# A change to a kernel

A Trainium2 kernel in raw Bass. Each change is traced through the code before it is run; then its result is given, and at the end why.

## The inputs

From the reference program:

~~~python
D_MODEL = 2048
BATCH = 1
SEQ = 256
DEPTH = 1
HEAD_DIM = 128
N_HEADS = D_MODEL // HEAD_DIM
N_HEADS_SB = N_HEADS // 2
N_HEADS_DIL = N_HEADS - N_HEADS_SB
D_SB = N_HEADS_SB * HEAD_DIM
D_DIL = N_HEADS_DIL * HEAD_DIM
QKV_WIDTH = 3 * (D_SB + D_DIL)
DILATED_BRANCHES = ((128, 1), (512, 4), (2048, 16))
QUERY_BLOCK = 128
D_FF = 5504
CONV_WIDTH = 3
ROPE_THETA = 10000.0
RMS_EPS = 1e-6
MIX_WIDTH = D_MODEL
LRU_WIDTH = MIX_WIDTH // 2
GMLP_WIDTH = MIX_WIDTH - LRU_WIDTH
IN_WIDTH = 2 * LRU_WIDTH + 2 * GMLP_WIDTH
LRU_HEADS = 8
LRU_HEAD_DIM = LRU_WIDTH // LRU_HEADS
CONV_WIDTH_2 = 4
CONV_LEFT = 2
LRU_C = 8.0
GMLP_HEADS = 8
GMLP_HEAD_DIM = GMLP_WIDTH // GMLP_HEADS
CHUNK = 128
PEER_HEADS = 8
PEER_KEYS = 128
PEER_EXPERTS = PEER_KEYS * PEER_KEYS
PEER_TOPK = 16
PEER_QDIM = 256
PEER_HALF = PEER_QDIM // 2
PEER_BLOCK = 128
EPS = 1e-6
_drawn_inputs = setup_inputs
def setup_inputs(seed=0):
    out = dict(first_inputs(seed))
    for name, value in second_inputs(seed + 1).items():
        if name != "x":
            out[name + "_2"] = value
    return out
def setup_inputs(seed=0):
    import zlib
    import numpy as np
    out = dict(_drawn_inputs(seed))
    spreads = {}
    factors = {'mix_norm_g_2': 3.428,
     'lru_b_a_2': 32.302,
     'lru_b_x_2': 8.0,
     'gmlp_ln_g_2': 35.243,
     'gmlp_ln_b_2': 38.586,
     'ffn_norm_g_2': 30.168,
     'final_norm_g_2': 8.019,
     'conv_b_2': 2.908,
     'gmlp_b_s_2': 3.747}
    for name, (base, spread) in spreads.items():
        noise = np.random.default_rng([zlib.crc32(name.encode()), seed]).standard_normal(out[name].shape)
        drawn = base * np.exp(spread * noise) if base else spread * noise
        out[name] = __import__('jax').numpy.asarray(drawn.astype(out[name].dtype))
    for name, factor in factors.items():
        out[name] = (out[name] * factor).astype(out[name].dtype)
    return out
~~~

## The kernel

This version passes the check below. Parts that the changes do not touch are left out, as marked.

~~~python
import concourse.bass as bass
from concourse import mybir
import numpy as np
F32 = mybir.dt.float32
F32R = mybir.dt.float32r
U32 = mybir.dt.uint32
F16 = mybir.dt.float16
ALU = mybir.AluOpType
ACT = mybir.ActivationFunctionType
AX = mybir.AxisListType
D = 2048
T = 256
TS = 42
TD = T - TS
# ... lines 15 to 23 left out
RANGES = [(0, 43), (43, 86), (86, 128)]
NI = 43
# ... lines 26 to 44 left out
for _a, _b in RANGES:
# ... lines 46 to 55 left out
LO_COUNT, _n = [], {True: 0, False: 0}
for _u in range(NP // 2):
    _n[on_pool(_u)] += 1
    LO_COUNT.append((_n[False], _n[True]))
UPQ, QQ = 4, 2
GROUPS = 128 // TS
GP = GROUPS * TS
ROWS = -(-128 // GROUPS)
NROW = 2 * ROWS
PLACES = [P_U[r] + 4 + 10 * k for r in (1, 2) for k in range((16, 15)[r - 1])]
PLACES += [P_VV[r] + (12, 3, 3)[r] + int((3.0, 3.2, 3.4)[r] * k) for r in range(3) for k in range((52, 51, 39)[r])]
SLOT = {p - P_U[0]: k for k, p in enumerate(sorted(PLACES))}
assert len(SLOT) == 2 * NROW + 1
def half(tb):
    return slice(tb * 128, (tb + 1) * 128)
def quarter(fb):
    return slice(fb * 512, (fb + 1) * 512)
ATT = 16 * 8
class Mat:
    def __init__(self, at, name, kb, n=KC):
        self.hl = at(name, kb, [128, 2, n, T], F32R)
        self.h, self.l = self.hl[:, 0, :, :], self.hl[:, 1, :, :]
def build(nc, A, out):
    sems = {}
    def S(name):
        if name not in sems:
            sems[name] = nc.alloc_semaphore("s_" + name)
        return sems[name]
    def at(name, kb, shape, dt=F32):
        return nc.alloc_sbuf_tensor_at(name, shape, dt, offset=BASE + int(kb * KB))
    RA, RB, RC = 78, 110, 142
    x = at("x", 0, [128, 2, D])
    raw = [at(f"raw{i}", 16 + 8 * i, [128, 4, 512]) for i in range(NR)]
# ... lines 89 to 94 stand in the diff
    lv = at("lv", 74.625, [128, 96])
    lz = at("lz", 75.125, [128, 96])
    st = at("st", 75.5, [128, 256])
    eps, one = cst[:, 0:1], cst[:, 1:2]
    warm = at("warm", RB + 30, [128, 128])
    XA, XB = Mat(at, "XA", RA), Mat(at, "XB", RB)
    ps = nc.alloc_psum_tensor("ps", [128, 8, 512], F32)
    bank = [ps[:, i, :] for i in range(8)]
    gp = at("gp", RC, [128, D])
    tmp0 = at("tmpx", RB, [128, 2, D])
    vt = at("vt", RC, [128, 2, D])
    QK = at("QK", RC + 16, [128, 4, 2, T])
    am_sb = at("am_sb", RC + 24, [128, 384])
    am_dl = at("am_dl", RC + 25.5, [128, 384])
    mul_dl = at("mul_dl", RC + 27, [128, 384])
    cosT = at("cosT", RC + 28.5, [128, T])
    sinT = at("sinT", RC + 29.5, [128, T])
    tri = at("tri", RC + 30.5, [128, 128])
    ones = at("ones", RC + 31, [128, 128])
    tdl = [at(f"tdl{j}", RC + 32 + 2 * j, [128, 512]) for j in range(6)]
    tsb = [at(f"tsb{j}", RC + 44 + 2 * j, [128, 512]) for j in range(6)]
    g1 = at("g1", RC + 56, [128, D])
    fo = at("fo", RC, [128, 2, D])
    g2 = at("g2", RC + 24, [128, D])
    junk1 = at("junk", RC + 32, [128, 2, 512])
    junkx1, junkf1 = at("junkx", RC + 36, [128, 2, 512]), at("junkf", RC + 40, [128, 512])
    tmp1 = at("tmp2", RB, [128, 2, D])
    Y = Mat(at, "Y", RB, NF)
    up = [at(f"up{i}", RB + 94 + i, [128, T]) for i in range(3)]
    acc = [at(f"acc{i}", RB + 86 + i, [128, T]) for i in range(8)]
    fo2 = at("fo2", RA, [128, 2, D])
    g3 = at("g3", RA + 16, [128, D])
    g4 = at("g4", RA + 24, [128, D])
# ... lines 128 to 146 left out
    SG = -(-NI * TD // 8) / 32
    S_, G_ = at("S_", RB, [128, NI, TD]), at("G_", RB + SG, [128, NI, TD])
    hl = at("hl", RB, [128, 2, int(SG * 256)], F32R)[:, :, 0:NI * TD].rearrange("p a (i t) -> p a i t", t=TD)
    ah, al = hl[:, 0, :, :], hl[:, 1, :, :]
# ... lines 151 to 156 left out
    sel_ij = at("sel_ij", 73, [128, 2, TD, 2], F16)
    sel_g = at("sel_g", o + 5.375, [128, TD, 2, 2], F16)
    ioh = at("ioh", 72.625, [128, 128], F16)
    o = RB + 2 * SG
    HV = 7.0625
    hrep, vsum = at("hrep", o + HV, [128, D]), at("vsum", o + HV, [128, D])
    yT = [at("yT0", 8, [128, 8, TD]), at("yT1", o + HV + 8, [128, 8, TD])]
# ... lines 164 to 187 left out
    assert 73 * KB + 8 * TD <= 74.6875 * KB and 2 * TG * WI <= 0.75 * KB and 4 * TG * WI <= 1.375 * KB
    assert 5.375 * KB + 8 * TD <= HV * KB
    S_BUSY = int((SG - 16) * 256 / TD)
# ... lines 191 to 195 left out
    yE = at("yE", RB + 2 * SG, [128, 4, TD])
# ... lines 197 to 200 left out
    for a, b in RANGES:
# ... lines 202 to 212 left out
    def split_hi(e, g):
# ... lines 214 to 220 left out
        e.copy(hiR[:, r:r + 2, :], raw[n % NR][:, q:q + 2, :]).then_inc(S("hi"), 1)
# ... lines 222 to 233 left out
    def wide(e, g, q, X, dst, nt):
# ... lines 235 to 237 left out
        for j in range(4):
            k = 4 * q + j
            wh, wl = hi[:, j * 128:(j + 1) * 128], lo[:, j * 128:(j + 1) * 128]
            e.matmul(both, wh, X.hl[:, :, k, 0:nt], start=(k == 0), stop=False, skip_group_check=True)
            m = e.matmul(dst[:, 0:nt], wl, X.h[:, k, 0:nt], start=False, stop=(k == KC - 1), skip_group_check=True)
# ... lines 243 to 249 left out
            e.matmul(dst, wh, X.h[:, k, :], start=(k == 0), stop=False)
            e.matmul(dst, wh, X.l[:, k, :], start=False, stop=False)
            m = e.matmul(dst, wl, X.h[:, k, :], start=False, stop=(k == KC - 1))
        m.then_inc(S("piece"), 1)
    def moving(e, g, xh, xl, dsts, first, last):
        wait_piece(e, g)
        hi, lo = hiR[:, g % NQ, :], loR[:, g % NQ, :]
        for tb in range(2):
            ah_, al_ = xh[:, half(tb)], xl[:, half(tb)]
            e.matmul(dsts[tb], ah_, hi, start=first, stop=False)
            e.matmul(dsts[tb], ah_, lo, start=False, stop=False)
            m = e.matmul(dsts[tb], al_, hi, start=False, stop=last)
        m.then_inc(S("piece"), 1)
    norm_tmp = [tmp0, tmp1, tmp2, tmp3]
    norm_gain = [gp, g2, g4, g5]
    norm_load = [("gp", 32), ("g2", 16), ("ffn_const", 32), ("g5", 16)]
    norm_to = [XA, XA, XB, XA]
    norm_rs = [st[:, 4:6], st[:, 36:38], st[:, 68:70], st[:, 100:102]]
    def norm_bank(q, tb):
        return 4 + (2 * q + tb) % 4
    def dve_norm_scale(e, i, q):
        if q == 0:
            e.wait_ge(S(norm_load[i][0]), norm_load[i][1])
        for tb in range(2):
            if i in (1, 2):
                e.wait_ge(S("xb"), 8 * (i - 1) + 2 * q + tb + 1)
            e.scalar_tensor_tensor(norm_tmp[i][:, tb, quarter(q)], x[:, tb, quarter(q)], norm_rs[i][:, tb:tb + 1],
                                   norm_gain[i][:, quarter(q)], ALU.mult, ALU.mult).then_inc(S("ntmp"), 1)
    def pe_norm_turn(e, i, q):
        for tb in range(2):
            e.wait_ge(S("ntmp"), 8 * i + 2 * q + tb + 1)
            if q >= 2:
                e.wait_ge(S("nlo"), 8 * i + 2 * (q - 2) + tb + 1)
            b = norm_bank(q, tb)
            for j in range(4):
                c = q * 512 + j * 128
                m = e.transpose(bank[b][:, j * 128:(j + 1) * 128], norm_tmp[i][:, tb, c:c + 128], ident[:, :])
            m.then_inc(S("ntr"), 1)
    def act_norm_hi(e, i, q):
        for tb in range(2):
            e.wait_ge(S("ntr"), 8 * i + 2 * q + tb + 1)
            e.copy(norm_to[i].h[:, 4 * q:4 * q + 4, half(tb)],
                   bank[norm_bank(q, tb)][:, :].rearrange("p (k t) -> p k t", k=4)).then_inc(S("nhi"), 1)
    def dve_norm_lo(e, i, q, tbs=(0, 1)):
        for tb in tbs:
            e.wait_ge(S("nhi"), 8 * i + 2 * q + tb + 1)
            e.tensor_tensor(norm_to[i].l[:, 4 * q:4 * q + 4, half(tb)],
                            bank[norm_bank(q, tb)][:, :].rearrange("p (k t) -> p k t", k=4),
                            norm_to[i].h[:, 4 * q:4 * q + 4, half(tb)].bitcast(F32),
                            ALU.subtract).then_inc(S("nlo"), 1)
    TURN_FIRST = [2, 1, 1, 2]
    TURN_AT = [{4: 2, 8: 3}, {2: 1, 6: 2, 10: 3}, {2: 1, 6: 2, 10: 3}, {2: 2, 4: 3}]
    KEEP = [(36, 10), (30, 6), (30, 6), (16, 6)]
    def pe_keep(e, i, n, b):
        for _ in range(KEEP[i][n]):
            a = warm if (i, n) == (0, 0) else ident
            e.matmul(bank[b][:, 0:128], a[:, :], a[:, :], start=True, stop=True)
    def pe_norm_first(e, i, b):
        pe_keep(e, i, 0, b)
        if i == 0:
            e.wait_ge(S("gp"), 32)
        for q in range(TURN_FIRST[i]):
            pe_norm_turn(e, i, q)
        pe_keep(e, i, 1, b)
    def pe_norm_next(e, i, n):
        if n in TURN_AT[i]:
            pe_norm_turn(e, i, TURN_AT[i][n])
    def act_root(e, n, ss):
        e.activation(ss[:, 2:4], ss[:, 0:2], ACT.Sqrt, bias=eps, scale=1.0 / D).then_inc(S("sqrt"), 1)
    def dve_root(e, n, ss):
        e.wait_ge(S("sqrt"), n + 1)
        e.reciprocal(ss[:, 4:6], ss[:, 2:4]).then_inc(S("rs"), 1)
        e.wait_ge(S("rs"), n + 1)
    def dve_sum_parts(e, n, col):
        e.reduce_sum(st[:, col + 8:col + 10], st[:, col:col + 8].rearrange("p (a b) -> p a b", a=2),
                     AX.X).then_inc(S("part"), 1)
    out_fo = [fo, fo2]
    out_gain = [g1, g3]
    out_load = [("att_const", ATT), ("ffn_const", 32)]
    out_junk = [junk1, junk2]
    out_col = [8, 40]
    out_banks = [[(0, 1), (2, 3), (0, 1), (2, 3)], [(6, 7), (0, 1), (2, 3), (4, 5)]]
    def dve_out_evac(e, i, fb, end):
        cs = quarter(fb)
        if fb == 0:
            e.wait_ge(S(out_load[i][0]), out_load[i][1])
        e.wait_ge(S("piece"), end)
        e.tensor_tensor(out_fo[i][:, 1, cs], bank[out_banks[i][fb][1]][:, :], out_gain[i][:, cs],
                        ALU.mult).then_inc(S("fo"), 1)
        e.wait_ge(S("fsq"), 8 * i + 2 * fb + 1)
        e.tensor_tensor(out_fo[i][:, 0, cs], bank[out_banks[i][fb][0]][:, :], out_gain[i][:, cs],
                        ALU.mult).then_inc(S("fo"), 1)
    def act_out_square(e, i, fb):
        for tb in range(2):
# ... lines 344 to 357 left out
        for tb in (1, 0):
# ... lines 359 to 365 left out
        for tb in (1, 0):
# ... lines 367 to 390 left out
        for tb in range(2):
# ... lines 392 to 394 left out
        for tb in range(2):
# ... lines 396 to 406 left out
        for tb in range(2):
# ... lines 408 to 442 left out
    def pe_attention(e, s):
        for h in range(8):
# ... lines 445 to 457 left out
            elif d == 11:
                e.wait_ge(S("dl_pr"), 2 * h + 2)
                for j in range(3):
                    m = e.transpose(bank[2][:, j * 128:(j + 1) * 128], tdl[3][:, j * 128:(j + 1) * 128], ident[:, :])
# ... lines 462 to 502 left out
    def act_attention(e, s):
        j, left = divmod(s - 4, 4)
        if left == 0 and 0 <= j < 32:
# ... lines 506 to 513 left out
            e.copy(QK[:, (2 * h + kind) % 4, a, :], bank[j % 2][:, T:2 * T]).then_inc(S("qk_part"), 1)
        for h in range(8):
# ... lines 516 to 528 left out
            elif d == 12:
                e.wait_ge(S("dl_tr"), h + 1)
                e.copy(tdl[2][:, 0:384], bank[2][:, 0:384]).then_inc(S("dl_pt"), 1)
# ... lines 532 to 542 left out
            elif d == 20:
                e.wait_ge(S("dl_y"), h + 1)
                e.copy(XB.h[:, 8 + h, :], tdl[3][:, 0:T]).then_inc(S("dl_hi"), 1)
# ... lines 546 to 570 left out
            elif d == 20:
                e.wait_ge(S("sb_y"), h + 1)
                e.copy(XB.h[:, h, :], tsb[3][:, 0:T]).then_inc(S("sb_hi"), 1)
    def dve_attention(e, s):
        j, left = divmod(s - 5 if s != 128 else 124, 4)
        if left == 0 and 0 <= j < 32 and s != 129:
# ... lines 577 to 665 left out
    def act_up_part(e, t):
# ... lines 667 to 669 left out
        e.copy(up[t % 3][:, :], bank[t % 8][:, T:2 * T]).then_inc(S("up_part"), 1)
# ... lines 671 to 684 left out
    def act_ffn(e, s):
        c, d = divmod(s - FFN0, 8)
# ... lines 687 to 696 left out
        if d == 0:
            act_up_part(e, 2 * c + 1)
            e.wait_ge(S("conv"), 4 * c + 2)
            e.activation(acc[2 * r][:, :], acc[2 * r][:, :], ACT.Gelu_apprx_tanh).then_inc(S("gate"), 1)
        elif d == 2:
            act_tap(e, 2 * c + 1, NF + c, acc[2 * r + 1])
        elif d == 5:
            e.wait_ge(S("gated"), c + 1)
            e.copy(Y.h[:, c, :], acc[2 * r][:, :]).then_inc(S("y_hi"), 1)
    def dve_ffn(e, s):
        c, d = divmod(s - FFN0, 8)
# ... lines 708 to 718 left out
    def pool_ffn(e, s):
        c, d = divmod(s, 8)
# ... lines 721 to 732 left out
    def pe_mixer(e, s):
        p, d = divmod(s - 22, 24)
# ... lines 735 to 746 left out
        p, d = divmod(s - 21, 24)
# ... lines 748 to 758 left out
    def act_mixer(e, s):
        j, d = divmod(s - 4, 4)
        if d == 0 and 0 <= j < 24:
            p, v = divmod(j, 6)
            e.wait_ge(S("piece"), P_IN + 4 * j + 4)
            if v >= 4:
                e.activation(guT[:, 2 * p + v - 4, :], bank[j % 3][:, 0:T], ACT.Gelu_apprx_tanh).then_inc(S("inev"), 1)
            elif v % 2:
                e.copy(grT[:, 2 * p + v // 2, :], bank[j % 3][:, 0:T]).then_inc(S("inev"), 1)
            else:
                if j == 0:
                    e.wait_ge(S("xpz"), 16)
                e.copy(xp[2 * p + v // 2][:, 2:258], bank[j % 3][:, 0:T]).then_inc(S("inev"), 1)
        p, d = divmod(s - 16, 24)
# ... lines 773 to 780 left out
        for p in range(4):
            d = s - 24 * p
            if d == 20:
                for i in range(2):
                    c = 2 * p + i
                    e.wait_ge(S("inev"), 6 * p + 2 + 2 * i)
                    e.activation(grT[:, c, :], grT[:, c, :], ACT.Gelu_apprx_tanh).then_inc(S("grg"), 1)
# ... lines 788 to 820 left out
            elif d in (41, 43):
                c = 2 * p + (d - 41) // 2
                e.wait_ge(S("hprod"), c + 1)
                e.copy(XA.h[:, c, :], lQ[c % 2][:, 0, :]).then_inc(S("l_hi"), 1)
        p, d = divmod(s - 25, 24)
        if d in (0, 4) and 0 <= p < 4:
            c = 2 * p + d // 4
            e.wait_ge(S("gm_mul"), c + 1)
            e.copy(XA.h[:, 8 + c, :], gm[c % 2][:, :]).then_inc(S("gm_hi"), 1)
    def dve_mixer(e, s):
# ... lines 831 to 859 left out
        p, d = divmod(s - 22, 24)
# ... lines 861 to 870 left out
    def pool_mixer(e, s):
# ... lines 872 to 890 left out
        p, d = divmod(s - 23, 24)
# ... lines 892 to 896 left out
        p, d = divmod(s - 25, 24)
# ... lines 898 to 906 left out
        for tb in range(2):
# ... lines 908 to 929 left out
        for tb in range(2):
# ... lines 931 to 940 left out
        for tb in range(2):
            if s - 2 * tb == 9:
                e.wait_ge(S("ln_g"), tb + 1)
                if tb == 0:
                    e.wait_ge(S("mix_const"), 64)
                e.tensor_tensor(gv[:, tb, :], gv[:, tb, :], lnb[:, :], ALU.add).then_inc(S("ln_out"), 1)
    TK0, TKP = 10, 8
    TKN = 36
    SP_IX = 8
    DEC0 = TK0 + 8 * TKP + 2
    DECP = 16
    ND = 28
    def pairs(a):
        return a.unsqueeze(2).to_broadcast([128, a.shape[1], 2])
    def pe_choice(e, s):
        h, d = divmod(s - TK0, TKP)
        if d == 0 and 0 <= h < 8:
            for tb in range(2):
                if tb == 0:
                    e.wait_ge(S("qT"), 2 * h + 2)
                    if h == 0:
                        e.wait_ge(S("choice_const"), 48)
                if h:
                    e.wait_ge(S("tk_cp"), 2 * h + tb - 1)
                for p in range(2):
                    m = e.matmul(bank[4 + tb][:, half(p)], qT[2 * h + p][:, half(tb)], skT[:, 2 * h + p, :],
                                 start=True, stop=True)
                m.then_inc(S("tk_sc"), 1)
        for n in range(2):
            if s - (DEC0 + DECP * n) == 13:
                e.wait_ge(S("dec"), ND * n + ND)
                if n == 0:
                    e.wait_ge(S("tk_cp"), 15)
                else:
                    e.wait_ge(S("sel"), 1)
                for i, a in enumerate((fl[4], fl[5], fl[7])):
                    m = e.transpose(bank[4][:, i * 128:(i + 1) * 128], a[:, :], ident[:, :])
                m.then_inc(S("d_tr"), 1)
    def act_choice(e, s):
        c, d = divmod(s - 4, 4)
        if s in (4, 7):
            c, d = 0, 7 - s
        if d == 0 and 0 <= c < 16:
            e.wait_ge(S("piece"), P_Q + (4 * c + 4 if c else 7))
            e.copy(qT[c][:, :], bank[c % 4][:, 0:T]).then_inc(S("qT"), 1)
        h, d = divmod(s - TK0, TKP)
        if d == 1 and 0 <= h < 8:
            for tb in range(2):
                e.wait_ge(S("tk_sc"), 2 * h + tb + 1)
                if h:
                    e.wait_ge(S("tk"), TKN * (h - 1) + 20)
                e.copy(sc[tb][:, :, :].rearrange("p a b -> p (a b)"), bank[4 + tb][:, 0:T]).then_inc(S("tk_cp"), 1)
        for n, tb in enumerate((1, 0)):
            d = s - (DEC0 + DECP * n)
            if d == 8:
                e.wait_ge(S("dec"), ND * n + 25)
                e.activation(fl[6][:, :], fl[6][:, :], ACT.Exp).then_inc(S("d_exp"), 1)
            elif d == 14:
                e.wait_ge(S("d_tr"), n + 1)
                w = min(128, TD - 128 * tb)
                ts = slice(128 * tb, 128 * tb + w)
                for i in range(2):
                    e.copy(sel_ij[:, i, ts, :], pairs(bank[4][:, i * 128:i * 128 + w])).then_inc(S("sel_g"), 1)
                e.mul(sel_g[:, ts, 0, :], pairs(bank[4][:, 256:256 + w]), 4096.0).then_inc(S("sel_g"), 1)
    def dve_choice(e, s):
        lo8, hi8 = slice(0, 8), slice(8, 16)
        chains = [(0, 0), (0, 1), (1, 0), (1, 1)]
        for h in range(8):
            d = s - TK0 - TKP * h
            if d == 2:
                for n, (tb, p) in enumerate(chains):
                    e.wait_ge(S("tk_cp"), 2 * h + tb + 1)
# ... lines 1013 to 1056 left out
        for n, tb in enumerate((1, 0)):
# ... lines 1058 to 1130 left out
            elif d == 14:
                e.wait_ge(S("sel_g"), 3 * n + 3)
                w = min(128, TD - 128 * tb)
# ... lines 1134 to 1138 left out
    NG = -(-TD // TG)
    def gate_at(r, s):
        return [n for n in range(NG) if GATE0[r] + int(GATE_STEP[r] * n) == s]
    def dve_gates(e, r, s):
        i0, i1 = RANGES[r]
        ni = i1 - i0
        for n in gate_at(r, s):
            k, v = NG * r + n, n % 2
            w = min(TG, TD - TG * n)
            ts = slice(TG * n, TG * n + w)
            odd = i0 % 2
# ... lines 1150 to 1154 left out
            e.tensor_tensor(OI[:, 0:w, 0:wi].rearrange("p t (a b) -> p t a b", b=2),
                            sel_ij[:, 0, ts, :].unsqueeze(2).to_broadcast(twos),
                            ioh[:, i0 - odd:i0 - odd + wi].rearrange("p (a b) -> p a b", b=2).unsqueeze(1)
                            .to_broadcast(twos), ALU.is_equal).then_inc(S("g_oi"), 1)
            if k >= 2:
                e.wait_ge(S("g_mm"), k - 1)
            e.tensor_tensor(OJ[v][:, 0:w, :].rearrange("p t (a b) -> p t a b", b=2),
                            sel_ij[:, 1, ts, :].unsqueeze(2).to_broadcast([128, w, 64, 2]),
                            ioh[:, :].rearrange("p (a b) -> p a b", b=2).unsqueeze(1).to_broadcast([128, w, 64, 2]),
                            ALU.is_equal).then_inc(S("g_og"), 1)
            e.wait_ge(S("g_oi"), k + 1)
            e.tensor_tensor(OG[v][:, 0:w, :, 0:wi].rearrange("p t h (a b) -> p t h a b", b=2),
                            OI[:, 0:w, 0:wi].rearrange("p t (a b) -> p t a b", b=2).unsqueeze(2)
                            .to_broadcast([128, w, 2, wi // 2, 2]),
                            sel_g[:, ts, :, :].unsqueeze(3).to_broadcast([128, w, 2, wi // 2, 2]),
                            ALU.mult).then_inc(S("g_og"), 1)
    def pe_gates(e, r, s):
        ni = RANGES[r][1] - RANGES[r][0]
        for n in gate_at(r, s - 2):
            k, v, b = NG * r + n, n % 2, u_bank(r) + 2 + n % 2
            e.wait_ge(S("g_og"), 2 * k + 2)
            if n >= 2:
                e.wait_ge(S("g_ev"), k - 1)
            odd = RANGES[r][0] % 2
            for j in range(min(TG, TD - TG * n)):
                for w in range(2):
                    m = e.matmul(bank[b][:, ni * j:ni * j + ni], OJ[v][:, j, :], OG[v][:, j, w, odd:odd + ni],
                                 start=(w == 0), stop=(w == 1))
            m.then_inc(S("g_mm"), 1)
    def act_gates(e, r, s):
        ni = RANGES[r][1] - RANGES[r][0]
        for n in gate_at(r, s - 3):
            k, b = NG * r + n, u_bank(r) + 2 + n % 2
            e.wait_ge(S("g_mm"), k + 1)
# ... lines 1189 to 1197 stand in the diff
        if left or not 0 <= i < i1 - i0:
            return
        e.wait_ge(S("piece"), P_U[r] + 4 * i + 4)
        if r == 0 and i == 0:
# ... lines 1202 to 1222 stand in the diff
        if 0 <= i < i1 - i0 - 1:
            todo = [i]
        elif i == i1 - i0 + 1:
            todo = [i1 - i0 - 1]
        else:
            return
        for i in todo:
            e.wait_ge(S("s_gelu"), i0 + i + 1)
            if i == 0:
                e.wait_ge(S("g_ev"), NG * (r + 1))
            e.tensor_tensor(G_[:, i, :], S_[:, i, :], G_[:, i, :], ALU.mult).then_inc(S("gated_s"), 1)
    def act_act(e, r, p):
        i = p + 9
        i0, i1 = RANGES[r]
        if not 0 <= i < i1 - i0:
            return
        e.wait_ge(S("gated_s"), i0 + i + 1)
        e.copy(ah[:, i, :], G_[:, i, :]).then_inc(S("a_hi"), 1)
    def dve_act(e, r, p):
        i = p + 7
        i0, i1 = RANGES[r]
        if not 0 <= i < i1 - i0:
            return
        e.wait_ge(S("a_hi"), i0 + i + 1)
        e.tensor_tensor(al[:, i, :], G_[:, i, :], ah[:, i, :].bitcast(F32), ALU.subtract).then_inc(S("a_lo"), 1)
    def u_bank(r):
        return 4 * (r % 2)
    def v_bank(r, f):
        return (u_bank(r) + 4 * (1 - f % 2)) % 8
    def experts_out(e, r, f, i):
        i0, i1 = RANGES[r]
        g = P_VV[r] + (i1 - i0) * f + i
        wait_piece(e, g)
        hi, lo = hiR[:, g % NQ, :], loR[:, g % NQ, :]
        for j in range(4):
            wh, wl = hi[:, j * 128:(j + 1) * 128], lo[:, j * 128:(j + 1) * 128]
            b = bank[v_bank(r, f) + j]
            e.matmul(b[:, 0:2 * TD].rearrange("p (a t) -> p a t", a=2), wh, hl[:, :, i, :], start=(i == 0), stop=False,
                     skip_group_check=True)
            m = e.matmul(b[:, 0:TD], wl, hl[:, 0, i, :], start=False, stop=(i == i1 - i0 - 1), skip_group_check=True)
# ... lines 1263 to 1265 left out
    def dve_v_sum(e, r, s):
        f, d = divmod(s, RANGES[r][1] - RANGES[r][0])
# ... lines 1268 to 1270 left out
        e.wait_ge(S("piece"), P_VV[r] + (RANGES[r][1] - RANGES[r][0]) * (f + 1))
        to = yT[f // 2][:, 4 * (f % 2):4 * (f % 2) + 4, :]
        b = v_bank(r, f)
        if r:
            e.wait_ge(S("v_sum"), 8 * (r - 1) + 2 * f + 2)
            e.tensor_tensor(to, to, ps[:, b:b + 4, 0:TD], ALU.add).then_inc(S("v_sum"), 1)
        else:
            e.tensor_copy(to, ps[:, b:b + 4, 0:TD]).then_inc(S("v_sum"), 1)
        e.wait_ge(S("v_sum"), 8 * r + 2 * f + 1)
        e.tensor_tensor(to, to, ps[:, b:b + 4, TD:2 * TD], ALU.add).then_inc(S("v_sum"), 1)
# ... lines 1281 to 1283 left out
    def pool_rows(e, s):
# ... lines 1285 to 1289 left out
        elif m is not None and m + RN < 2 * NROW:
# ... lines 1291 to 1295 left out
    def act_rows(e, s):
        if SLOT.get(s - 1) == NROW:
            e.wait_ge(S("sp_g"), 1)
            e.activation(gated[0:GP, :], gated[0:GP, :], ACT.Gelu_apprx_tanh).then_inc(S("sp_g"), 1)
    def dve_rows(e, s):
# ... lines 1301 to 1305 left out
        if m is not None:
# ... lines 1307 to 1316 left out
                e.tensor_scalar(vsum[0:GP, cs], rg, gated[0:GP, 0:1], None, ALU.mult).then_inc(S("sp_use"), 1)
            else:
                e.wait_ge(S("sp_use"), m - 1)
                e.scalar_tensor_tensor(vsum[0:GP, cs], rg, gated[0:GP, j:j + 1], vsum[0:GP, cs], ALU.mult, ALU.add).then_inc(
                    S("sp_use"), 1)
        if SLOT.get(s) == NROW:
            e.wait_ge(S("sp_use"), NROW)
            e.tensor_tensor(gated[0:GP, :], dots[0:GP, :, 0], dots[0:GP, :, 1], ALU.add).then_inc(S("sp_g"), 1)
    Y_AT = [NI - 1 + 26 + (NI - 1) * f for f in range(3)]
    ROWS_AT = Y_AT[2] - 8
    SQUARE_AT = [ROWS_AT + 6, ROWS_AT + 9, ROWS_AT + 17]
    def y_bank(f, tb):
        return v_bank(2, f) + tb if f < 3 else v_bank(2, 2) + 2 + tb
    def wait_end(e, j):
        if j < 3:
            e.wait_ge(S("v_end"), j + 1)
        else:
            e.wait_ge(S("piece"), NP)
    def act_end_part(e):
        for j in range(4):
            wait_end(e, j)
            e.copy(yE[:, j, :], bank[v_bank(2, 3) + j][:, TD:2 * TD]).then_inc(S("y_act"), 1)
    def dve_end_part(e):
        e.wait_ge(S("v_sum"), 16)
        for j in range(4):
            y = yT[1][:, 4 + j, :]
            e.wait_ge(S("y_act"), j + 1)
            e.tensor_tensor(y, y, bank[v_bank(2, 3) + j][:, 0:TD], ALU.add).then_inc(S("v_sum"), 1)
            e.wait_ge(S("v_sum"), 16 + 6 + 2 * j + 1)
            e.tensor_tensor(y, y, yE[:, j, :], ALU.add).then_inc(S("v_sum"), 1)
    def pe_end_turn(e):
        e.wait_ge(S("sp_x"), 4)
        for j in range(4):
            e.wait_ge(S("v_sum"), 16 + 6 + 2 * j + 2)
            for tb, n in ((0, 128), (1, TD - 128)):
                m = e.transpose(bank[y_bank(3, tb)][0:n, j * 128:(j + 1) * 128],
                                yT[1][:, 4 + j, 128 * tb:128 * tb + n], ident[:, :])
                if j == 3:
                    m.then_inc(S("y_tr"), 1)
    def pool_gain(e, f):
        cs = quarter(f)
        e.wait_ge(S("end_const"), 48)
        e.wait_ge(S("xfsq"), 2 * f + 2)
        e.tensor_tensor(xr[:, :, cs], xr[:, :, cs], gf[:, None, cs].to_broadcast([128, 2, 512]),
                        ALU.mult).then_inc(S("y_out"), 1)
    def pe_y_turn(e, f):
        e.wait_ge(S("v_sum"), 16 + 2 * f + 2)
        if f == 2:
            e.wait_ge(S("sp_x"), 4)
        for tb, n in ((0, 128), (1, TD - 128)):
            for j in range(4):
                m = e.transpose(bank[y_bank(f, tb)][0:n, j * 128:(j + 1) * 128],
                                yT[f // 2][:, 4 * (f % 2) + j, 128 * tb:128 * tb + n], ident[:, :])
            m.then_inc(S("y_tr"), 1)
    def pe_rows_sum(e):
        e.wait_ge(S("sp_use"), 2 * NROW)
        e.wait_ge(S("end_const"), 48)
        e.wait_ge(S("v_sum"), 16 + 6)
        for f in range(4):
            m = e.matmul(bank[v_bank(2, 2) + f][:, :], sel4[0:GP, :], vsum[0:GP, quarter(f)], start=True, stop=True)
        m.then_inc(S("sp_sum"), 1)
    def dve_rows_sum(e):
        e.wait_ge(S("sp_sum"), 1)
        e.wait_ge(S("end_const"), 48)
        e.wait_ge(S("xacc"), 4)
        for f in range(4):
            e.tensor_tensor(xr[:, 1, quarter(f)], xr[:, 1, quarter(f)], bank[v_bank(2, 2) + f][:, :],
                            ALU.add).then_inc(S("sp_x"), 1)
    def dve_y_sum(e, f):
        cs = quarter(f)
        for tb, n in ((0, 128), (1, TD - 128)):
            e.wait_ge(S("y_tr"), 2 * f + tb + 1)
            if f == 0:
                e.wait_ge(S("end_const"), 48)
            if f >= 2 and tb:
                e.wait_ge(S("sp_x"), 4)
            e.tensor_tensor(xr[0:n, tb, cs], xr[0:n, tb, cs], bank[y_bank(f, tb)][0:n, :], ALU.add).then_inc(
                S("xacc"), 1)
    def act_x_square(e, f):
        for tb in range(2):
            e.wait_ge(S("xacc"), 2 * f + tb + 1)
            if tb:
                e.wait_ge(S("sp_x"), 4)
            if f:
                e.wait_ge(S("xfsq"), 2 * f + tb - 1)
            e.activation(junk4[:, tb, :], xr[:, tb, quarter(f)], ACT.Square,
                         accum_out=st[:, 120 + 4 * tb + f:121 + 4 * tb + f]).then_inc(S("xfsq"), 1)
    def pe_program(e):
        e.wait_ge(S("cst"), 3)
# ... lines 1406 to 1441 left out
        for n in range(4 * UPQ):
            q, j = divmod(n, UPQ)
# ... lines 1444 to 1482 left out
        for n, (fb, k) in enumerate(WO2_ORDER):
            pair = (2 * (fb % 2), 2 * (fb % 2) + 1)
            if n == 0:
                e.wait_ge(S("inev"), 24)
            elif (fb, k) == (1, 0):
                e.wait_ge(S("gm_add"), 8)
            elif fb >= 2 and k == 0:
                e.wait_ge(S("x2"), 2 * (fb - 1))
            e.wait_ge(S("l_lo" if k < 8 else "gm_lo"), k % 8 + 1)
            moving(e, P_WO2 + n, XA.h[:, k, :], XA.l[:, k, :], [bank[b][:, :] for b in pair], k == 0, k == 7)
            pe_mixer(e, 96 + n)
        e.wait_ge(S("x2"), 6)
        pe_norm_first(e, 3, 0)
        for n in range(4 * QQ):
            q, c = divmod(n, QQ)
            pe_norm_next(e, 3, n)
            if c == 0:
                e.wait_ge(S("nlo"), 24 + 2 * q + 2)
            stationary(e, P_Q + n, q, XA, bank[c][:, 0:T])
            pe_choice(e, n)
        for c in range(QQ, 16):
            if c == 2:
                e.wait_ge(S("x2"), 8)
            elif c >= 4:
                e.wait_ge(S("qT"), c - 3)
            for q in range(4):
                stationary(e, P_Q + 4 * c + q, q, XA, bank[c % 4][:, 0:T])
                pe_choice(e, 4 * c + q)
        for r, (i0, i1) in enumerate(RANGES):
            n = i1 - i0
            for i in range(n):
                if r and i == 0:
# ... lines 1515 to 1534 stand in the diff
                    if r == 2:
                        e.wait_ge(S("xacc"), 2 * f - 2)
                for i in range(n):
# ... lines 1538 to 1543 stand in the diff
                    if r == 2 and n * f + i == ROWS_AT:
                        pe_rows_sum(e)
        pe_end_turn(e)
    def act_program(e):
        ss = st[:, 0:6]
        e.wait_ge(S("cst"), 2)
        act_sqrt_table(e, 0)
        e.wait_ge(S("x0"), 16)
        e.activation(tmp0[:, 0, :], x[:, 0, :], ACT.Square, accum_out=ss[:, 0:1]).then_inc(S("xsq"), 1)
        e.wait_ge(S("xsq"), 2)
        act_root(e, 0, ss)
        act_norm_hi(e, 0, 0)
        split_hi(e, 0)
        split_hi(e, 2)
        act_norm_hi(e, 0, 1)
        split_hi(e, 4)
        split_hi(e, 6)
        act_norm_hi(e, 0, 2)
        split_hi(e, 8)
        act_norm_hi(e, 0, 3)
        e.wait_ge(S("start_const"), 48)
        e.activation(lz[:, 16:32], lv[:, 72:88], ACT.Abs).then_inc(S("lam_a"), 1)
        e.wait_ge(S("lam_a"), 1)
        e.activation(lz[:, 0:16], lz[:, 16:32], ACT.Exp, scale=-1.0).then_inc(S("lam_a"), 1)
        for i in range(64):
            if i + LA >= 10:
                split_hi(e, P_V + i + LA)
            if i % 16 == 0 and i:
                act_values(e, i // 16 - 1)
        for s in range(128):
            split_hi(e, P_QK + s + LA)
            if s == 0:
                act_values(e, 3)
            act_attention(e, s)
        for n in range(64):
            if n:
                split_hi(e, P_WO + n + LA)
            act_attention(e, 128 + n)
            if n == 0:
                split_hi(e, P_WO + LA)
            for fb, end in ((0, 30), (1, 31), (2, 47)):
                if n == end + 1:
                    if fb == 0:
                        e.wait_ge(S("sb_lo"), 8)
                        e.wait_ge(S("dl_lo"), 8)
                    e.wait_ge(S("piece"), P_WO + end + 1)
                    act_out_square(e, 0, fb)
            if n in CROSS_AT:
                act_cross(e, 0, CROSS_AT.index(n))
            if n == 46:
                act_sqrt_table(e, 1)
# ... lines 1595 to 1600 stand in the diff
            act_ffn(e, s)
        for n in range(4 * NF):
            split_hi(e, P_DN + n + LA)
            act_ffn(e, 8 * NF + n)
            if n % NF == 0 and n:
                e.wait_ge(S("piece"), P_DN + n)
                act_out_square(e, 1, n // NF - 1)
            if n % NF == 8 and n > 8:
                act_cross(e, 1, n // NF - 1)
            if n == 60:
                act_sqrt_table(e, 2)
        split_hi(e, P_GV + LA)
        act_branch(e, 1, P_GV)
        for n in range(32):
            if n + LA >= 12:
                split_hi(e, P_GV + n + LA)
            if n == 16:
                act_gv(e, 0)
        for s in range(96):
            split_hi(e, P_IN + s + LA)
            if s == 0:
                act_gv(e, 1)
            act_layer_norm(e, s)
            act_mixer(e, s)
        for n in range(64):
            split_hi(e, P_WO2 + n + LA)
            act_mixer(e, 96 + n)
            if n - 1 in WO2_END:
                act_x2_square(e, WO2_END.index(n - 1))
        split_hi(e, P_Q + LA)
        act_x2_square(e, 3)
        e.wait_ge(S("part"), 3)
        act_root(e, 5, st[:, 96:102])
# ... lines 1634 to 1641 left out
        for r, (i0, i1) in enumerate(RANGES):
            n = 4 * (i1 - i0)
# ... lines 1644 to 1670 left out
        for tb, cs in ((1, slice(0, 1024)), (1, quarter(2)), (0, quarter(2))):
            e.mul(xr[:, tb, cs], xr[:, tb, cs], st[:, 132 + tb:133 + tb]).then_inc(S("y_act"), 1)
    def act_values(e, fb):
        pair = (2 * (fb % 2), 2 * (fb % 2) + 1)
        e.wait_ge(S("piece"), P_V + 16 * fb + 16)
        for tb in range(2):
            e.copy(vt[:, tb, quarter(fb)], bank[pair[tb]][:, :]).then_inc(S("vt"), 1)
    def act_gv(e, fb):
        e.wait_ge(S("piece"), P_GV + 16 * fb + 16)
        for tb in range(2):
            e.activation(gv[:, tb, quarter(fb)], bank[2 * fb + tb][:, :], ACT.Gelu_apprx_tanh).then_inc(S("gv"), 1)
    def act_x2_square(e, fb):
        for tb in range(2):
# ... lines 1684 to 1688 left out
    def dve_program(e):
# ... lines 1690 to 1692 left out
        e.memset(warm[:, :], 0.0).then_inc(S("cst"), 1)
# ... lines 1694 to 1754 left out
                split_lo(e, P_GV + n + LA)
        for s in range(96):
            split_lo(e, P_IN + s + LA)
            dve_layer_norm(e, s - 1)
            dve_mixer(e, s)
        for n in range(64):
            split_lo(e, P_WO2 + n + LA)
            dve_mixer(e, 96 + n)
            if n in WO2_END:
                dve_x2(e, WO2_END.index(n))
        split_lo(e, P_Q + LA)
        dve_x2(e, 3)
        e.wait_ge(S("x2sq"), 8)
        dve_sum_parts(e, 5, 88)
        dve_root(e, 5, st[:, 96:102])
        dve_norm_scale(e, 3, 0)
        dve_norm_scale(e, 3, 1)
        dve_norm_lo(e, 3, 0)
        dve_norm_lo(e, 3, 1)
        dve_norm_scale(e, 3, 2)
        dve_norm_scale(e, 3, 3)
        dve_norm_lo(e, 3, 2)
        split_lo(e, P_Q + 6)
        dve_norm_lo(e, 3, 3)
        for s in range(64):
            if s + LA >= 8:
                split_lo(e, P_Q + s + LA)
            dve_choice(e, s)
        for r, (i0, i1) in enumerate(RANGES):
            n = 4 * (i1 - i0)
            for s in range(n):
                split_lo(e, P_U[r] + s + LA)
                if r == 0:
# ... lines 1788 to 1802 stand in the diff
                    dve_v_sum(e, r, s)
                dve_rows(e, P_VV[r] - P_U[0] + s)
                if r == 2 and s == ROWS_AT + 3:
                    dve_rows_sum(e)
                for f in range(3):
                    if r == 2 and s == Y_AT[f] + 4:
                        dve_y_sum(e, f)
        dve_end_part(e)
        dve_y_sum(e, 3)
        e.wait_ge(S("xfsq"), 8)
        dve_sum_parts(e, 6, 120)
        dve_root(e, 6, st[:, 128:134])
        e.wait_ge(S("end_const"), 48)
        e.wait_ge(S("y_out"), 3)
        e.tensor_scalar(xr[:, 0, 0:1024], xr[:, 0, 0:1024], st[:, 132:133], None, ALU.mult).then_inc(S("y_out"), 1)
        for tb in (1, 0):
            e.scalar_tensor_tensor(xr[:, tb, quarter(3)], xr[:, tb, quarter(3)], st[:, 132 + tb:133 + tb],
                                   gf[:, quarter(3)], ALU.mult, ALU.mult).then_inc(S("y_out"), 1)
    def dve_x2(e, fb):
        e.wait_ge(S("piece"), P_WO2 + WO2_END[fb])
        for tb in range(2):
            e.tensor_tensor(x[:, tb, quarter(fb)], x[:, tb, quarter(fb)], bank[2 * (fb % 2) + tb][:, :],
                            ALU.add).then_inc(S("x2"), 1)
    def dve_lambda(e, i):
        e_, z_, z2, pl, sp_ = (lz[:, 16 * j:16 * j + 16] for j in range(5))
        lam, c2, c4 = lv[:, 72:88], lz[:, 80:96], st[:, 200:216]
        n = i - 8
        if n == 0:
            e.wait_ge(S("lam_a"), 2)
        if 1 <= n <= 24:
            e.wait_ge(S("lam"), n)
        if n == 0:
            e.tensor_scalar(z2, e_, 2.0, None, ALU.add).then_inc(S("lam"), 1)
# ... lines 1836 to 1858 left out
    def pool_program(e):
# ... lines 1860 to 1872 left out
        for s in range(P_VV[2] + 4 * (RANGES[2][1] - RANGES[2][0]) - P_U[0]):
# ... lines 1874 to 1878 left out
    def sp_program(e):
# ... lines 1880 to 1882 left out
        load(e, "gp", ident[:, :], A["ident"])
# ... lines 1884 to 1888 left out
        for n in range(NR, NT):
# ... lines 1890 to 1903 left out
            elif n == P_GV // 4 + 4:
                e.wait_ge(S("piece"), P_GV)
                e.wait_ge(S("ntr"), 24)
# ... lines 1907 to 1920 left out
            elif n == P_Q // 4 + 4:
                e.wait_ge(S("ntmp"), 32)
                load(e, "x_out", xd.ap().rearrange("t p d -> p t d"), x[:, :, :])
                for j in range(GROUPS):
                    load(e, "hrep", hrep[TS * j:TS * j + TS, :], tmp3[TD - 128:128, 1, :])
            elif n == P_U[0] // 4 + 12:
                e.wait_ge(S("x_out"), 16)
                e.wait_ge(S("sp_ix"), SP_IX)
                for j in range(GROUPS):
                    own, to, cs = slice(TD - 128, 128), slice(TS * j, TS * j + TS), slice(ROWS * j, ROWS * j + ROWS)
# ... lines 1931 to 1943 left out
        for tb, half_row, by_dve, by_act in ((0, 0, 4, 0), (1, 0, 4, 5), (1, 1, 5, 6), (0, 1, 6, 7)):
# ... lines 1945 to 1955 left out
def _constants():
# ... lines 1957 to 1960 left out
    c = {"ident": np.eye(128), "tri": (k >= q).astype(f), "ones": np.ones((128, 128)),
# ... lines 1962 to 1970 left out
    c["sel4"] = ((TD - 128 + k % TS == q) & (k < GP)).astype(f)
# ... lines 1972 to 1985 left out
def _mov(W, pieces=None):
    K, F = W.shape
    a = W.reshape(K // 128, 128, F // 512, 512)
    if pieces is None:
# ... lines 1990 to 1995 left out
def kernel(**inputs):
# ... lines 1997 to 2033 left out
    a["v"] = np.stack([v[i, :, f] for i0, i1 in RANGES for f in range(4) for i in range(i0, i1)]).reshape(
# ... lines 2035 to 2055 left out
~~~

## The check

Each version is built for the chip and then run in the instruction-level simulator with its race detector on. The run must end, and the outputs must be finite and agree with the reference within bounds. A version can fail by a data race, a semaphore race, a deadlock, NaN or inf, wrong values, a read of memory that it has not written, or a refusal by the build. The simulator fills memory that was never written with NaN and refuses most reads of bytes that still belong to an earlier tile.

## Change 1, to the kernel above

~~~diff
--- before.py
+++ after.py
@@ -89,6 +89,7 @@
     hiR = at("hiR", 40, [128, NQ, 512], F32R)
     loR = at("loR", 56, [128, NQ, 512], F32R)
     ident = at("ident", 72, [128, 128])
+    identr = at("identr", 72, [128, 128], F32R)
     cst = at("cst", 72.5, [128, 8])
     cw = at("cw", 73, [128, 4, 86])
     hg = at("hg", 74.5, [128, 16])
@@ -1189,9 +1190,15 @@
             w = min(TG, TD - TG * n)
             e.mul(G_[:, 0:ni, TG * n:TG * n + w], bank[b][:, 0:w * ni].rearrange("p (t i) -> p i t", t=w),
                   1.0 / 4096).then_inc(S("g_ev"), 1)
-    FOUR = 36
     def u_of(r, i):
-        return (0, 1, 6, 7)[i % 4] if r == 0 and i < FOUR else u_bank(r) + i % 2
+        n = RANGES[r][1] - RANGES[r][0]
+        if r == 0:
+            return (0, 1, 6, 7)[(i - n + 2) % 4]
+        if i < 2 or i >= n - 2:
+            return u_bank(r) + (i if i < 2 else i - n + 2)
+        return (4 - u_bank(r)) + (i - 2) % 4
+    def u_before(r, i):
+        return max((b for b in range(i) if u_of(r, b) == u_of(r, i)), default=None)
     def act_u_part(e, r, s):
         i, left = divmod(s - 5, 4)
         i0, i1 = RANGES[r]
@@ -1202,21 +1209,22 @@
             e.wait_ge(S("hrep"), 16 * GROUPS)
         elif r == 0 and i == S_BUSY:
             e.wait_ge(S("sel"), 2)
-        e.copy(S_[:, i, :], bank[u_of(r, i)][:, TD:2 * TD]).then_inc(S("u_part"), 1)
-    def dve_u_sum(e, r, s):
-        i, left = divmod(s - 6, 4)
+        e.copy(ah[:, i, :], bank[u_of(r, i)][:, TD:2 * TD]).then_inc(S("u_part"), 1)
+    def pe_u_sum(e, r, s):
+        i, left = divmod(s - 5, 4)
         i0, i1 = RANGES[r]
         if left or not 0 <= i < i1 - i0:
             return
         e.wait_ge(S("u_part"), i0 + i + 1)
-        e.tensor_tensor(S_[:, i, :], S_[:, i, :], bank[u_of(r, i)][:, 0:TD], ALU.add).then_inc(S("u_sum"), 1)
+        e.matmul(bank[u_of(r, i)][:, 0:TD], identr[:, :], ah[:, i, :], start=False, stop=True,
+                 skip_group_check=True).then_inc(S("u_sum"), 1)
     def act_gelu(e, r, s):
         i, left = divmod(s - 8, 4)
         i0, i1 = RANGES[r]
         if left or not 0 <= i < i1 - i0:
             return
         e.wait_ge(S("u_sum"), i0 + i + 1)
-        e.activation(S_[:, i, :], S_[:, i, :], ACT.Gelu_apprx_tanh).then_inc(S("s_gelu"), 1)
+        e.activation(S_[:, i, :], bank[u_of(r, i)][:, 0:TD], ACT.Gelu_apprx_tanh).then_inc(S("s_gelu"), 1)
     def dve_gated(e, r, p):
         i0, i1 = RANGES[r]
         i = p + 12
@@ -1515,20 +1523,22 @@
                     e.wait_ge(S("v_sum"), 8 * r - 2)
                 if r == 0 and i == 0:
                     e.wait_ge(S("qT"), 16)
-                if r == 0 and 4 <= i < FOUR + 2:
-                    e.wait_ge(S("u_sum"), i - 3)
-                elif i >= 2 and (r or i >= FOUR + 2):
-                    e.wait_ge(S("u_sum"), i0 + i - 1)
+                if r and i == 2:
+                    e.wait_ge(S("v_sum"), 8 * r)
+                if u_before(r, i) is not None:
+                    e.wait_ge(S("s_gelu"), i0 + u_before(r, i) + 1)
                 for q in range(4):
                     wide(e, P_U[r] + 4 * i + q, q, XA, bank[u_of(r, i)], TD)
                     if r == 0:
                         pe_choice(e, 64 + 4 * i + q)
+                    pe_u_sum(e, r, 4 * i + q)
                     pe_gates(e, r, 4 * i + q)
             for f in range(4):
                 if f == 0:
                     e.wait_ge(S("v_sum"), 8 * r)
+                    e.wait_ge(S("s_gelu"), i1 - 2)
                 elif f == 1:
-                    e.wait_ge(S("u_sum"), i1)
+                    e.wait_ge(S("s_gelu"), i1)
                     e.wait_ge(S("g_ev"), NG * (r + 1))
                 else:
                     e.wait_ge(S("v_sum"), 8 * r + 2 * f - 2)
@@ -1538,6 +1548,8 @@
                     if f == 0:
                         e.wait_ge(S("a_lo"), i0 + i + 1)
                     experts_out(e, r, f, i)
+                    if f == 0:
+                        pe_u_sum(e, r, 4 * n + i)
                     for y in range(3):
                         if r == 2 and n * f + i == Y_AT[y]:
                             pe_y_turn(e, y)
@@ -1595,6 +1607,8 @@
         split_hi(e, P_UP + LA)
         act_branch(e, 0, P_UP)
         e.wait_ge(S("start_const"), 48)
+        e.wait_ge(S("ntr"), 16)
+        e.copy(identr[:, :], ident[:, :])
         for s in range(8 * NF):
             if s + LA >= 12:
                 split_hi(e, P_UP + s + LA)
@@ -1788,15 +1802,12 @@
                     dve_choice(e, 64 + s)
                 else:
                     dve_v_sum(e, r - 1, P_U[r] - P_VV[r - 1] + s)
-                dve_u_sum(e, r, s)
                 dve_gates(e, r, s)
                 dve_gated(e, r, s - n)
                 dve_act(e, r, s - n)
                 dve_rows(e, P_U[r] - P_U[0] + s)
             for s in range(n):
                 split_lo(e, P_VV[r] + s + LA)
-                if s < 4:
-                    dve_u_sum(e, r, n + s)
                 dve_gated(e, r, s)
                 dve_act(e, r, s)
                 if s < n:
~~~

### Trace

1. The hunks, in order.
- Allocation: `identr`, F32R, [128,128], at 72 KiB, the same bytes as `ident`.
- `FOUR` goes. `u_of` gets a new bank map over PSUM banks 0 to 7, and `u_before` names the previous user of a bank.
- `act_u_part` copies the upper half of the bank into `ah[:, i, :]` (F32R, the bytes of `S_`). `dve_u_sum` becomes `pe_u_sum`, a matmul of `identr` and `ah` with `start=False` onto `[:, 0:TD]`, incrementing `u_sum`. `act_gelu` now reads PSUM and writes `S_`.
- PE U loop: bank reuse waits move from `u_sum` to `s_gelu`; `v_sum >= 8r` is added at i = 2; `pe_u_sum` is called per step. At f = 0 and f = 1 the waits are `s_gelu >= i1-2` and `>= i1`.
- PE V loop: `pe_u_sum(e, r, 4n+i)` at f = 0.
- ACT: `wait_ge(S("ntr"), 16)` and `e.copy(identr[:, :], ident[:, :])`.
- DVE: both `dve_u_sum` calls go.

2. Bank map, r = 0, n = 43. The index is (i-41) % 4. i=0 gives 3, bank 7; i=1 bank 0; i=2 bank 1; i=3 bank 6; i=4 bank 7; i=41 bank 0; i=42 bank 1. Gates use banks 2, 3 and the choice uses 4, 5. Do they overlap? They do not. `u_before` is i-4, so i=4 waits `s_gelu >= 1`. First use of banks 0, 1 stays behind `qT >= 16`. Bank 7 was last read by `dve_norm_lo` (q=3, tb=1), and the PE passed `nlo >= 24+2*3+2 = 32` earlier. Closed by those waits.

3. Bank map, r = 1 (n = 43, `u_bank` 4): i=0,1 use 4,5; i=2..40 use 0..3; i=41,42 use 4,5; gates use 6,7. For r = 2 (n = 42): 0,1, then 4..7, then 0,1; gates 2,3. Do banks 0..3 still hold the V sums of r=0, f=3 (`v_bank(0,3)` = 0)? `v_sum >= 8` at i=2 covers both DVE reads of f=3. For r=2, `v_bank(1,3)` = 4 and `v_sum >= 16` covers it. At f=0, `v_bank(1,0)` = 0: the last user is i=40, and `s_gelu >= 84` means i0+40+1 = 84. For r=0, `v_bank` 4..7: last users i=39 (bank 6) and i=40 (bank 7), `s_gelu >= 41`. For r=2: i=39, 86+40 = 126 = i1-2. At f=1 `s_gelu >= i1` covers the last two. The counts agree.

4. Can the new waits form a cycle? `pe_u_sum` for i is issued at step 4i+5, after the pieces of i (steps 4i..4i+3), and waits on `u_part`, which needs `piece >= P_U+4i+4` (at r = 0 also `hrep` at i=0 and `sel` at i=`S_BUSY`). The gelu of i-4 needs `u_sum` issued at step 4i-11, before the PE wait at step 4i. At f=0 the wait needs `pe_u_sum` of i=n-3, step 4n-7, and of i=n-2 nothing; the last one, i=n-1, comes at step 4n+1, inside f=0 at i=1, before the f=1 wait. The PE waits `a_lo >= i0+i+1` at f=0; `dve_gated` for the last i sits at p = n+1-12 and needs `s_gelu` of n-1, whose matmul was issued at i=1. The ACT step order (lines 1644 to 1670) is left out. No cycle appears in the printed lines.

5. Accumulation. `wide` opens the bank with `start=(k == 0)` and writes both halves, so the bits of `[:, 0:TD]` are set. No other `start=True` matmul hits that bank before `pe_u_sum`. The matmul adds `identr.T @ ah`, 214 fp32 columns, inside one bank. ACT read of the upper half precedes it through `u_part`; the gelu follows it through `u_sum`, so the bank conflict that the Trainium skill's page "PSUM — Partial Sum Buffer" describes for two engines on one bank is excluded. The gelu overwrites the bytes of `ah[:, i, :]` only after `u_sum`, which fires on the matmul's completion. The upper half is the hi-weight times lo-activation term, small, so F32R rounding of it is a minor error.

6. Removed DVE waits: `u_part` only, which moves to the PE. `dve_gated` still waits `s_gelu` before reading `S_`, and `act_act` still waits `gated_s` before rewriting `ah`. Nothing else leaned on the removed block.

7. The copy and earlier readers of `ident`. `ntr` counts 8 per norm, so 16 means all transposes of norm 1 finished. Norm 1's `pe_keep(e, 1, 1, b)` matmuls, which read `ident`, are issued after turn q=0 and before turns 1 to 3 (`TURN_AT[1]`). The page "TensorE: Matmul & The Clock Gate" states that matmuls complete in program order, so these and the attention transposes have finished. Turn 3 is issued at n=10 and needs pieces up to about 10; `split_hi` in the loop resumes at s+LA >= 12. The last of the earlier splits lie in `act_branch`, which is left out, as is `LA`. The write-after-read side is closed by `ntr >= 16`.

8. The copy and later readers. It writes all 512 bytes per partition of `ident` and has no `then_inc`. The next readers are `pe_norm_first(e, 2, ...)`: `pe_keep` and `pe_norm_turn`, after the FFN. Does anything order them? The next ACT instructions in the loop include `split_hi`, whose copy carries `.then_inc(S("hi"), 1)`, and `act_up_part` with `.then_inc(S("up_part"), 1)`. The ScalarE queue is strict FIFO per the PSUM page; that is issue order. The same engine's later increments are therefore the only carriers. The PE consumes `hiR` through `wait_piece` (body left out) for hundreds of later pieces, and waits, through `a_lo`, on ACT's `a_hi`. More directly, `pe_u_sum` waits `u_part`, incremented by an ACT copy issued far later in the same stream. `pe_norm_turn` for norm 2 waits `ntmp`, which DVE gives after `dve_root` waited on ACT's `sqrt`, also issued after the copy. Between the copy and the first read stand 8·NF + 4·NF steps, with ACT waits on its own later work through other engines. Whether a later instruction's increment vouches for an earlier one's completion on ScalarE, the Trainium skill does not say outright; this stays the open risk, and it is small since the engine is a single in-order pipe.

9. Legality and naming. The copy reads F32 and writes F32R in place over the same elements, a full overlap, on ScalarE in SBUF. It is the writer under the name `identr`, ahead of the first read in `pe_u_sum`. Values 0 and 1 survive rounding. Afterwards the transposes read the same bytes under the name `ident`, last written as `identr`. Both are raw allocations at a fixed offset in Bass, not pool tiles, and the bytes are written. `ah` is written as F32R by `act_u_part` just before the matmul reads it, and both matmul operands are F32R, in SBUF, 128 partitions. No SBUF space is added.

10. Weighing. Bank reuse, counts and accumulation close on printed lines. No fault is certain. The riskiest new access is the in-place write of `identr`: closed on the earlier side by `wait_ge(S("ntr"), 16)`, and on the later side by the PE's waits on later ACT increments. Behind it rank a race report on that unsignalled copy, a complaint about the aliased name, and a cycle in the unseen ACT order. The forecast is a pass.

Verdict before the run: it passes the check (chance of passing: 66 in 100).

### Result

The version read memory that it had not written, or went out of bounds.

~~~text
RuntimeError: Attempt to read data for sbuf tensor ident_55 (id: 12) accessed memory that's potentially conflicting with
  - identr_56 (line 85, 
~~~

## Trying a fix

The message refuses a read through sbuf tensor `ident_55` because its bytes conflict with `identr_56`. "line 85" follows `identr_56`, likely its allocation through `at`; the text is cut there, without the reader. The change puts `identr` at 72 KiB over `ident`. Then `e.copy(identr[:, :], ident[:, :])` before the FFN hands all 512 bytes per partition to `identr`. `pe_keep`, `pe_norm_turn`, `pe_choice`, `pe_y_turn` and `pe_end_turn` still read them as `ident` afterwards. Step 9 judged that harmless because the bytes are written; ownership was the fault. A repair needs one owner for every reader, left-out ones included, plus an F32R writer. Loading into a staging tensor beside `warm` and copying once, before the first transpose, gives both, and signals the copy. Fresh permanent space cannot be shown free.

~~~diff
--- before.py
+++ after.py
@@ -89,6 +89,7 @@
     hiR = at("hiR", 40, [128, NQ, 512], F32R)
     loR = at("loR", 56, [128, NQ, 512], F32R)
-    ident = at("ident", 72, [128, 128])
     identr = at("identr", 72, [128, 128], F32R)
+    ident = identr[:, :].bitcast(F32)
+    ident_in = at("ident_in", RB + 31, [128, 128])
     cst = at("cst", 72.5, [128, 8])
     cw = at("cw", 73, [128, 4, 86])
@@ -309,5 +310,5 @@
         pe_keep(e, i, 0, b)
         if i == 0:
-            e.wait_ge(S("gp"), 32)
+            e.wait_ge(S("identr"), 1)
         for q in range(TURN_FIRST[i]):
             pe_norm_turn(e, i, q)
@@ -1565,4 +1566,6 @@
         e.wait_ge(S("xsq"), 2)
         act_root(e, 0, ss)
+        e.wait_ge(S("gp"), 32)
+        e.copy(identr[:, :], ident_in[:, :]).then_inc(S("identr"), 1)
         act_norm_hi(e, 0, 0)
         split_hi(e, 0)
@@ -1608,6 +1611,4 @@
         act_branch(e, 0, P_UP)
         e.wait_ge(S("start_const"), 48)
-        e.wait_ge(S("ntr"), 16)
-        e.copy(identr[:, :], ident[:, :])
         for s in range(8 * NF):
             if s + LA >= 12:
@@ -1892,5 +1893,5 @@
         load(e, "x1", x[:, 1, :], A["x"][1])
         load(e, "gp", gp[:, :], A["g_pre_mix"].partition_broadcast(128))
-        load(e, "gp", ident[:, :], A["ident"])
+        load(e, "gp", ident_in[:, :], A["ident"])
         for n in range(NR):
             fetch(e, n)
~~~

Every reader now names one tensor, written once as F32R; the F32 readers use a bitcast view. The PE waits for the copy before its first `ident` read, and the copy waits for `gp` at 32, which depends on no transpose. Later XB writes follow through `identr`, `ntr` and `nhi`. Risks are an early left-out user of RB + 31, a left-out use of `ident` that a view does not support, and a hidden fault in the PSUM addition. A pass is more likely. Chance of passing: 76 in 100.

The patched version passed the check.

The run confirms that the patched version satisfies the check, though not on a chip. The patch ends the refusal and also signals the copy. The refused read would by the code have found the same values under either name, so on that point the patch satisfies the check's ownership rule and mends no wrong value. It gives up a direct load: the first transposes now wait for a ScalarE copy. That RB + 31 is free early rests on left-out lines. "A repair needs one owner for every reader" is too strong: reads before the original copy could keep the name `ident`.

## Why change 1 failed

The deciding rule comes from the check: the simulator refuses most reads of bytes that belong to another tensor, and raw allocations at fixed offsets are not exempt. Before the change, `load(e, "gp", ident[:, :], A["ident"])` was the only printed writer of those bytes, so reads as `ident` were safe. By the code a chip would have read the values 0 and 1 at that address under either name, so the refusal itself is the checker's (not run on a chip).

The trace in hindsight. Step 9 reached the fault and dismissed it. It says "Both are raw allocations at a fixed offset in Bass, not pool tiles, and the bytes are written." That assumed that the ownership rule applies to pool tiles only. The check's text makes no such exception, and it is stated for this raw Bass kernel. No printed line writes `ident` again after the copy, while the norms 2 and 3 and the final transposes read it later. Step 10 was wrong to state "No fault is certain": it ranked the aliased name below a race and forecast a pass.

Step 8 worried about the copy without `then_inc`. In the patched version the copy increments `identr` and the PE waits for it, so that concern is gone. The run ended in the refusal, not in a race report on the unsignalled copy. The bank maps and counts of steps 2 to 4 recount correctly.

To carry over. When a change adds a second name at the offset of an existing SBUF tensor and writes through it, list every later read under the old name. The simulator refuses most such reads unless the old name is written again first, for fixed-offset raw allocations too and even when the values are unchanged.
